# A change to a kernel

A Trainium2 kernel in raw Bass. Each change is traced through the code before it is run; then its result is given, and at the end why.

## The inputs

From the reference program:

~~~python
D_MODEL = 1024
BATCH = 1
SEQ = 512
DEPTH = 1
HEAD_DIM = 64
N_HEADS_A = 8
N_KV_A = 2
N_HEADS_B = 8
N_KV_B = 2
WIDTH_A = N_HEADS_A * HEAD_DIM
WIDTH_B = N_HEADS_B * HEAD_DIM
MIX_WIDTH = WIDTH_A + WIDTH_B
Q_BLOCK = 128
WINDOW = 128
GRID_W = 64
ROPE_THETA = 10000.0
EPS = 1e-6
D_FF = ((8 * D_MODEL + 3 * 256 - 1) // (3 * 256)) * 256
IN_COLS = (N_HEADS_A + 2 * N_KV_A + N_HEADS_B + 2 * N_KV_B) * HEAD_DIM
SPLITS = tuple(int(s) for s in np.cumsum([WIDTH_A, N_KV_A * HEAD_DIM, N_KV_A * HEAD_DIM,
                                           WIDTH_B, N_KV_B * HEAD_DIM])[:])
PLE_DIM = 256
D_POOL = D_MODEL // 2
POOL_WINDOWS = (2, 4, 8, 16)
N_POOL_GROUPS = len(POOL_WINDOWS)
POOL_GROUP_DIM = D_POOL // N_POOL_GROUPS
SB_HEADS = 8
SB_HEAD_DIM = 64
D_SB = SB_HEADS * SB_HEAD_DIM
D_FF_2 = ((8 * D_MODEL // 3 + 255) // 256) * 256
D_IN = D_POOL + 3 * D_SB + 2 * D_MODEL
RMS_EPS = 1e-6
_drawn_inputs = setup_inputs
def setup_inputs(seed=0):
    out = dict(first_inputs(seed))
    for name, value in second_inputs(seed + 1).items():
        if name != "x":
            out[name + "_2"] = value
    return out
def setup_inputs(seed=0):
    import zlib
    import numpy as np
    out = dict(_drawn_inputs(seed))
    spreads = {}
    factors = {'sink_b': 8.0,
     'norm_mix_2': 7.882,
     'pool_scale_2': 8.0,
     'norm_ffn_2': 19.236,
     'norm_ple_2': 64.0,
     'norm_final_2': 7.431,
     'p_2': 3.765,
     'w_ple_gate_2': 5.641,
     'w_ple_proj_2': 3.772}
    for name, (base, spread) in spreads.items():
        noise = np.random.default_rng([zlib.crc32(name.encode()), seed]).standard_normal(out[name].shape)
        drawn = base * np.exp(spread * noise) if base else spread * noise
        out[name] = __import__('jax').numpy.asarray(drawn.astype(out[name].dtype))
    for name, factor in factors.items():
        out[name] = (out[name] * factor).astype(out[name].dtype)
    return out
~~~

## The kernel

This version passes the check below. Parts that the changes do not touch are left out, as marked.

~~~python
D = 1024
S = 512
P = 128
KD = D // P
FF = 2816
KF = FF // P
HD = 64
NH = 8
NB = S // P
EPS = 1e-6
SCALE = HD ** -0.5
POOL_WINDOWS = (2, 4, 8, 16)
PADW = 16
# ... lines 14 to 41 left out
G_SINK = G_QN + 4
G_COLS = G_SINK + NH
C_ID, C_ONE, C_TRI, C_NEG1, C_SMASK = (P * i for i in range(5))
C_INVC = 5 * P
C1_AT = C_INVC + 4 * PADW
C_HONE, C_MASK = C1_AT, C1_AT + 2 * P
C_COSA, C_SINA, C_COSB, C_SINB = (C1_AT + 4 * P + S * i for i in range(4))
C_COLS = C_SINB + S
SINK_AT = 3 * P
ORDER1 = [5, 4, 0, 10, 1, 2, 6, 3, 7, 8, 9, 11]
LATE1 = 9
LATE_ROPE, LATE_TR, LATE_V = {9: 4, 10: 13}, 23, 25
V1 = [5, 11]
NORMED = [4, 0, 1, 2, 3]
ROPED = [c for c in ORDER1 if c not in V1]
HEAD_ROWS = [HD * (r // HD) + HD // 4 * (r % HD // 32) + (r % 16 if r % 32 < 16 else HD // 2 + r % 16) for r in range(P)]
PARTNER = [(r + 16) % 32 for r in range(32)]
ORDER2 = [*range(8, 12), *range(4, 8), *range(12, 16), *range(0, 4), *range(16, 32)]
STEPS = [(0, 2 * c + n, b, 0, NB) for c in range(NH // 2) for b in range(NB) for n in range(2)] + [
    (1, 2 * c + n, b, max(b - 1, 0), min(b + 2, NB)) for c in range(NH // 2) for b in range(NB) for n in range(2)]
def build(nc, xT, pT, weights, gains, consts, outT):
# ... lines 63 to 70 left out
    with ctx:
        def sb(name, shape, dt=f32, stack=ctx):
            return stack.enter_context(nc.sbuf_tensor(name, shape, dt))
# ... lines 74 to 80 left out
        with ExitStack() as attention:
            sb("w_hi_first", [P, 2, RAW], stack=attention)
            PT3 = sb("PT3", [P, NB, S], stack=attention)
# ... lines 84 to 92 left out
        ident = sb("ident", [P, P])
        ones = sb("ones", [P, P])
        gain = sb("gain", [P, G_COLS])
        stat = sb("stat", [P, 5, NB])
# ... lines 97 to 104 left out
        sqsum = sb("sqsum", [P, S])
        with ExitStack() as shared:
            diag = sb("diag", [P, NB, P], stack=shared)
        factors_sb = sb("factors_sb", [P, S])
        with ExitStack() as lowpart:
            h_lo = sb("h_lo", [P, KD, S], f32r, lowpart)
# ... lines 111 to 113 left out
        h_hi = sb("h_hi", [P, KD, S], f32r)
        with ExitStack() as st:
# ... lines 116 to 120 left out
            QA = sb("QA", [P, NH // 2, S], stack=st)
            QB = sb("QB", [P, NH // 2, S], stack=st)
            KA = sb("KA", [P, 2, S], stack=st)
            KB = sb("KB", [P, 2, S], stack=st)
            prob = sb("prob", [P, 3, S], stack=st)
            VA = sb("VA", [P, NB, P], stack=st)
            VB = sb("VB", [P, NB, P], stack=st)
            with ExitStack() as st2:
                c1 = sb("c1", [P, C_COLS - C1_AT], stack=st2)
            sb("c1_head", [P, C_COSA - C1_AT], stack=st)
            sb("c1_tables", [P, 4 * S], stack=st)
            PT = sb("PT", [P, 2, NB, S], stack=st)
            ysq = sb("ysq", [P, 2, S], stack=st)
            rt = sb("rt", [P, 5, S], stack=st)
# ... lines 135 to 142 left out
        with ExitStack() as st:
            with ExitStack() as st2:
                Q2 = sb("Q2", [P, 4, S], stack=st2)
                K2 = sb("K2", [P, 4, S], stack=st2)
                V2 = sb("V2", [P, NB, S], stack=st2)
# ... lines 148 to 161 left out
            GB = sb("GB", [P, KD, S], stack=st)
            UP = sb("UP", [P, 4, S], stack=st)
            inv_count = sb("inv_count", [P, 4 * PADW], stack=st)
            c2 = sb("c2", [P, 4 * P], f32r, st)
        with ExitStack() as st:
# ... lines 167 to 173 stand in the diff
        gate_ready = sem("gate_ready")
        hi_ready, lo_ready = sem("hi_ready"), sem("lo_ready")
        first_landed = [sem(f"first_landed{q}") for q in range(4)]
        first_hi, first_lo = sem("first_hi"), sem("first_lo")
        wq_landed, wq_hi_ready, wq_lo_ready = (sem(n) for n in ("wq_landed", "wq_hi_ready", "wq_lo_ready"))
        pool_done, pool_out = sem("pool_done"), sem("pool_out")
        group_done = sem("group_done")
        evac_act, evac_dve = sem("evac_act"), sem("evac_dve")
        x_landed = [sem(f"x_landed{i}") for i in range(5)]
        gain_landed, c0_landed, c1_landed, c2_landed, p_landed = (
# ... lines 184 to 192 stand in the diff
                             "pt_ready", "av_done", "ot_ready"))
        z_done, ln_done, sp_ready, sp_masked, cum_done, a_done, av2_done, ob_ready = (
            sem(n) for n in ("z_done", "ln_done", "sp_ready", "sp_masked", "cum_done", "a_done", "av2_done", "ob_ready"))
        c2_ready, sp_hi, sp_lo = sem("c2_ready"), sem("sp_hi"), sem("sp_lo")
        v2tr_done, v2_ready = sem("v2tr_done"), sem("v2_ready")
# ... lines 198 to 223 left out
        class Norm:
            def __init__(self, n, kind, before):
                self.n, self.before = n, before
# ... lines 227 to 243 left out
        n_group_a.r_bank = n_group_a.ss_bank = n_mix_pre.r_bank = n_mix_pre.ss_bank = SIDE_BANK
# ... lines 245 to 275 left out
                USED += [GROUP[phase, j + per - 1] for j in range(0, n, per)]
        assert len(USED) == N_UNITS
        block = ctx.enter_context(nc.Block())
        PT_slots = [PT[:, 0, :, :], PT[:, 1, :, :], w_raw[2][:, :].rearrange("p (k s) -> p k s", k=NB), PT3[:, :, :]]
# ... lines 280 to 285 stand in the diff
            return 4 + (s + 1) % 2
        def out_bank(c):
            return 6 if c < 7 else 5
        def roped_upto(j):
            return sum(c not in V1 for c in ORDER1[:j + 1])
# ... lines 291 to 342 left out
        def _(pool):
            def sum_squares(nm):
                if nm.before is not None:
                    pool.wait_ge(*nm.before.total(1))
                nc.gpsimd.memset(sqsum[:, :], 0.0).then_inc(nm.summed.sem, 1)
                for j in range(nm.sums - 1):
                    pool.wait_ge(*nm.squares(j + 1))
                    pool.wait_ge(*nm.summed(j + 1))
                    nc.gpsimd.tensor_tensor(sqsum[:, :], sqsum[:, :], sq[:, j % 2, :], ALU.add
                                            ).then_inc(nm.summed.sem, 1)
            def zero_masked(t):
                for at in (0, 512, 896, 1024):
                    v = t[:, at:at + P]
                    last = nc.gpsimd.affine_select(out=v, in_=v, compare_op=ALU.is_gt, fill=0.0, base=0,
# ... lines 357 to 363 stand in the diff
                pool.wait_ge(sp_ready, h + 1)
                zero_masked(E2[:, h % 2, :]).then_inc(sp_masked, 1)
            for nm in norms[7:]:
                sum_squares(nm)
        @block.tensor
        def _(pe):
            def mm(out, lhsT, rhs, start=True, stop=True, loose=False):
                return nc.tensor.matmul(out, lhsT, rhs, start=start, stop=stop, skip_group_check=loose)
            def three(bank, slot, t, hi, lo, start, stop):
                whi = (wp_hi if slot is None else w_hi[slot])[:, t * P:(t + 1) * P]
                wlo = (wp_lo if slot is None else w_lo[slot])[:, t * P:(t + 1) * P]
                mm(ps[:, bank, :], whi, hi, start, False)
                mm(ps[:, bank, :], whi, lo, False, False)
                return mm(ps[:, bank, :], wlo, hi, False, stop)
# ... lines 378 to 381 left out
            def group(slot, t0, ks, bank, hi, lo, start=True, stop=True, ready=None, hooks={}):
                for n, k in enumerate(ks):
                    if n in hooks:
                        hooks[n]()
                    if ready is not None:
# ... lines 387 to 390 left out
            def first_units(phase, u, units, ks, hi, lo, readies, before={}, per=2):
                for n, (k, ready) in enumerate(zip(ks, readies)):
                    if n in before:
                        before[n]()
# ... lines 395 to 407 left out
            def parts_of(count):
                return [count(k + 1) for k in KS]
            def unit(phase, u, j0, nchunks, ks, hi, lo, after=None, hooks={}):
                pe.wait_ge(lo_ready, u)
                for c in range(nchunks):
                    wait_bank(phase, j0 + c)
                    group(u % SLOTS, c * len(ks), ks, BANK[phase, j0 + c], hi, lo, hooks=hooks.get(j0 + c, {}))
                    if after:
                        after(j0 + c)
            def total(nm):
                if nm.before is None:
                    pe.wait_ge(c0_landed, 32)
                for src, ready, n in ((sqsum[:, :], nm.summed, nm.n), (sq[:, (nm.n - 1) % 2, :], nm.squares, nm.n)):
                    pe.wait_ge(*ready(n))
                    for b in range(NB):
                        last = mm(ps[:, nm.ss_bank, b:b + 1], src[:, b * P:(b + 1) * P], ones[:, 0:1],
                                  ready is nm.summed and b == 0, True, loose=True)
                last.then_inc(nm.total.sem, 1)
            def wide_total(nm):
                pe.wait_ge(*nm.summed(nm.sums))
# ... lines 428 to 433 stand in the diff
                    pe.wait_ge(*nm.before.factor_used)
                for b in range(NB):
                    last = spread(ps[:, nm.r_bank, b * P:(b + 1) * P], b)
                last.then_inc(nm.factor.sem, 1)
            KS = range(KD)
            def item(j):
                c = ORDER1[j]
                if c in V1:
                    pe.wait_ge(evac_act, EVAC["in1", j][1])
                    for b in range(NB):
                        last = nc.tensor.transpose(ps[:, vee_bank(j), b * P:(b + 1) * P],
                                                   y_of(j)[:, b * P:(b + 1) * P], ident[:, :])
                    last.then_inc(vtr_done, 1)
# ... lines 447 to 462 stand in the diff
                kind, h, b, k0, k1 = STEPS[2 * t]
                c = h // 2
                if t >= 2:
                    pe.wait_ge(exp_done, 2 * t - 2)
                else:
                    pe.wait_ge(evac_act, EVAC["in1", 10 + t][1])
# ... lines 469 to 474 stand in the diff
                    pe.wait_ge(v_ready, 2)
                q, k = (QA, KA) if kind == 0 else (QB, KB)
                w = (k1 - k0) * P
                at = SINK_AT - w if kind else 0
                if kind:
                    pe.wait_ge(sink_ready, 2 * (t - 16) + 2)
                for n in range(2):
                    r = slice(HD * n, HD * n + HD)
                    last = mm(ps[:, (2 * t + n) % 4, at:at + w], q[r, c, b * P:(b + 1) * P],
                              k[r, (c // 2 + n) % 2, k0 * P:k1 * P], True, kind == 0, loose=True)
                if kind:
                    for n in range(2):
                        bank = (2 * t + n) % 4
                        if b:
                            last = mm(ps[:, bank, at:at + P], ident_r[:, :], mask_r[:, 0, :], False, True, loose=True)
                        if b + 1 < NB:
                            last = mm(ps[:, bank, at + w - P:at + w], ident_r[:, :], mask_r[:, 1, :], False, True,
                                      loose=True)
                last.then_inc(s_done, 1)
            first_units("in1", 0, 1, KS, h_hi, h_lo, parts_of(n_mix_pre.lo))
            def beside(j):
                if j == 2:
                    total(n_mix_pre)
                if j == 3:
# ... lines 499 to 506 stand in the diff
                    if c:
                        pe.wait_ge(ot_ready, c)
                    else:
                        pe.wait_ge(hvar_ready, len(NORMED))
                    pe.wait_ge(pt_ready, 8 * (c + 1))
                order = ([(kb, 0, NB) for kb in range(NB)] if 2 * c < NH else
                         [(1, 0, 3), (0, 0, 2), (2, 1, 4), (3, 2, 4)])
                kb, q0, q1 = order[n]
                for g in (2 * c, 2 * c + 1):
                    r, v, kv = HD * (g % 2), (VA if g < NH else VB), (g % NH) // 4
                    part = mm(ps[r:r + HD, out_bank(c), q0 * P:q1 * P], v[:, kb, kv * HD:(kv + 1) * HD],
                              PT_slots[g % 4][:, kb, q0 * P:q1 * P], n == 0, n == len(order) - 1, loose=True)
# ... lines 519 to 521 left out
            for s, (kind, h, b, k0, k1) in enumerate(STEPS):
                if s and s % 2 == 0:
                    scores(s // 2 + 1)
# ... lines 525 to 531 left out
                for kb in range(k0, k1):
                    last = nc.tensor.transpose(ps[:, tr_bank(s), (kb - k0) * P:(kb - k0 + 1) * P],
                                               prob[:, s % 3, (kb - k0) * P:(kb - k0 + 1) * P], ident[:, :])
                last.then_inc(tr_done, 1)
                if s == 0:
                    scores(1)
# ... lines 538 to 547 left out
            first_units("out1", U_OUT1, 2, KS, h_hi, h_lo,
                        [nm.lo(k + 1) for nm in (n_group_a, n_group_b) for k in range(4)],
                        {1: total_group_b, 2: lambda: factor(n_group_b)})
            for u in range(2, UNITS_OUT1):
                unit("out1", U_OUT1 + u, 2 * u, 2, KS, h_hi, h_lo)
# ... lines 553 to 558 left out
            def ple_late(j):
                pe.wait_ge(wl_lo_ready, 1)
                wait_bank("plel", j)
                for k in range(2):
                    whi, wlo = (wl[:, j, part, k * P:(k + 1) * P] for part in range(2))
                    bank = ps[:, BANK["plel", j], :]
                    mm(bank, whi, p_hi[:, k, :], k == 0, False)
                    mm(bank, whi, p_lo[:, k, :], False, False)
                    last = mm(bank, wlo, p_hi[:, k, :], False, k == 1)
                last.then_inc(group_done, 1)
            def ffn(phase, down, u_ff, u_down, nm, mids0, wide):
                if wide:
                    first_units(phase, u_ff, 2, KS, h_hi, h_lo, parts_of(nm.lo), {KD - 1: lambda: wide_total(nm)})
                else:
                    first_units(phase, u_ff, 1, KS, h_hi, h_lo, parts_of(nm.lo))
                    unit(phase, u_ff + 1, 2, 2, KS, h_hi, h_lo, hooks={2: {3: lambda: wide_total(nm)}})
                for u in range(2, UNITS_FF):
                    unit(phase, u_ff + u, 2 * u, 2, KS, h_hi, h_lo)
# ... lines 577 to 594 left out
            def vee(i):
# ... lines 596 to 598 left out
                for b in range(NB):
                    last = nc.tensor.transpose(ps[:, 4 + i % 2, b * P:(b + 1) * P],
                                               hf[:, i % 2, b * P:(b + 1) * P], ident[:, :])
                last.then_inc(v2tr_done, 1)
            first_units("in2", U_IN2, 2, KS, h_hi, h_lo, parts_of(n_mix2.lo), {KD - 1: lambda: wide_total(n_mix2)})
            for u in range(2, 8):
                unit("in2", U_IN2 + u, 2 * u, 2, KS, h_hi, h_lo,
                     after=lambda j: vee(j - 9) if 9 <= j < 13 else None)
            def pool_map(i, bank):
# ... lines 608 to 610 left out
                mm(ps[:, bank, :], wq_hi[:, wt], pl_hi[:, i, :], True, False)
                mm(ps[:, bank, :], wq_hi[:, wt], pl_lo[:, i, :], False, False)
                mm(ps[:, bank, :], wq_lo[:, wt], pl_hi[:, i, :], False, True).then_inc(pool_done, 1)
# ... lines 614 to 637 left out
            def cumulate(h):
# ... lines 639 to 647 left out
                for kb in range(NB):
                    last = mm(Z[:, ZAT[kb]:ZAT[kb] + P], c2[:, 3 * P:4 * P], c2[:, 2 * P:3 * P], False, True,
                              loose=True)
# ... lines 651 to 679 left out
            for u in range(1, UNITS_OUT2):
                unit("out2", U_OUT2 + u, 2 * u, 2, KS, m_hi, m_lo)
            ffn("ff2", "down2", U_FF2, U_DOWN2, n_ffn2, KF, False)
            first_units("pleg", U_PLEG, 1, KS, h_hi, h_lo, parts_of(n_ple.lo))
            for u in range(1, 4):
                unit("pleg", U_PLEG + u, 2 * u, 2 if u < 3 else 1, KS, h_hi, h_lo,
                     hooks={2: {3: lambda: wide_total(n_ple)}})
            def final_part(i, src):
                for b in (2 * i, 2 * i + 1):
                    last = mm(ps[:, SUM_BANKS[i], b:b + 1], src[:, b * P:(b + 1) * P], ones[:, 0:1],
                              src is sums and b == 2 * i, True, loose=True)
# ... lines 691 to 699 left out
            for i in range(2):
                bank = ps[:, GATE_BANKS[i], half_of(i)]
                for k in KS:
                    t = slice((KD + k) * P, (KD + k + 1) * P)
                    mm(bank, w_hi[slot][:, t], h_hi[:, k, half_of(i)], k == 0, False)
                    mm(bank, w_hi[slot][:, t], h_lo[:, k, half_of(i)], False, False)
                    last = mm(bank, w_lo[slot][:, t], h_hi[:, k, half_of(i)], False, k == KD - 1)
                last.then_inc(half_done, 1)
            sums, square = sqsum[:, :], sq[:, 1, :]
# ... lines 709 to 717 left out
        def _(act):
            n_self = [0]
            def link(ins):
                n_self[0] += 1
                ins.then_inc(act_self, 1)
                act.wait_ge(act_self, n_self[0])
            def af(out, in_, func, **kw):
                return nc.scalar.activation(out, in_, func, **kw)
            def split(u):
                slot, width = u % SLOTS, tiles_of(u)
                act.wait_ge(*landed(u))
                af(w_hi[slot][:, 0:width * P], w_raw[slot][:, 0:width * P], ACT.Copy).then_inc(hi_ready, 1)
# ... lines 730 to 735 left out
            def guess(nm):
                act.wait_ge(*nm.var(1))
                link(af(stat[:, 1, :], stat[:, 0, :], ACT.Ln))
                af(stat[:, 2, :], stat[:, 1, :], ACT.Exp, scale=-0.5).then_inc(nm.guess.sem, 1)
            def high_one(nm, dst, k, n0):
                act.wait_ge(*nm.f32(k + 1))
                af(dst[:, n0 + k, :], hf[:, k % 2, :], ACT.Copy).then_inc(nm.hi.sem, 1)
            def high(nm, dst, n0=0):
                for k in range(nm.n):
                    high_one(nm, dst, k, n0)
            def late_part(nm, name, k):
                af(h_hi[:, k, :], X[:, k, :], ACT.Copy, scale=gcol(name, k)).then_inc(nm.hi.sem, 1)
                square(nm, k, X[:, k, :])
            def wide_guess(nm):
                act.wait_ge(*nm.var(1))
                link(af(hf[:, 1, :], hf[:, 0, :], ACT.Ln, scale=-2.0))
                af(hf[:, 1, :], hf[:, 1, :], ACT.Exp, scale=-0.5).then_inc(nm.guess.sem, 1)
            tables(LN_EXP)
            act.dma_start(gain[:, :], gains[:, :]).then_inc(gain_landed, 16)
            act.dma_start(ident[:, :], consts[:, C_ID:C_ID + P]).then_inc(c0_landed, 16)
            act.dma_start(ones[:, :], consts[:, C_ONE:C_ONE + P]).then_inc(c0_landed, 16)
            act.wait_ge(gain_landed, 16)
            for k in range(KD):
                if k < 2 or k % 2 == 0:
                    act.wait_ge(x_landed[k if k < 2 else k // 2 + 1], 16)
                af(h_hi[:, k, :], X[:, k, :], ACT.Copy, scale=gcol("norm_mix_pre", k)).then_inc(n_mix_pre.hi.sem, 1)
                if k % 2 == 0:
                    act.wait_ge(first_landed[k // 2], 16)
                    af(quarter(w_hi[0], k // 2), quarter(w_raw[0], k // 2), ACT.Copy).then_inc(first_hi, 1)
                if k == 0:
                    act.dma_start(c1[:, :], consts[:, C1_AT:]).then_inc(c1_landed, 16)
# ... lines 767 to 772 left out
            af(p_hi[:, :, :], hf[:, :, :], ACT.Copy).then_inc(p_hi_ready, 1)
            def vee_block(j, b):
                c = ORDER1[j]
                v = af((VA if c == 5 else VB)[:, b, :], ps[:, vee_bank(j), b * P:(b + 1) * P], ACT.Copy,
                       scale=stat[:, 3, b:b + 1])
                if b == NB - 1:
                    v.then_inc(v_ready, 1)
            def finish(j):
                c = ORDER1[j]
                if c in V1:
                    act.wait_ge(vtr_done, V1.index(c) + 1)
                    act.wait_ge(*n_mix_pre.root(1))
                    for b in range(NB):
# ... lines 786 to 793 stand in the diff
                    k = KA if c == 4 else KB
                    act.wait_ge(roped, ROPED.index(c) + 1)
                    for i in range(2):
                        last = af(k[HD * (1 - i):HD * (2 - i), 1, :], k[HD * i:HD * i + HD, 0, :], ACT.Copy)
                    last.then_inc(keys_ready, 1)
            act.wait_ge(c0_landed, 32)
            act.wait_ge(c1_landed, 16)
            af(ident_r[:, :], ident[:, :], ACT.Copy).then_inc(masks_ready, 1)
            af(mask_r[:, :, :], c1[:, C_MASK - C1_AT:C_MASK - C1_AT + 2 * P].rearrange("p (m c) -> p m c", m=2),
               ACT.Copy).then_inc(masks_ready, 1)
            def evacuate(j):
                c = ORDER1[j]
                act.wait_ge(group_done, GROUP["in1", j])
                if j == LATE1:
                    act.wait_ge(p_lo_ready, 1)
                if c in NORMED:
                    n = NORMED.index(c)
                    if n >= 2:
                        act.wait_ge(hsum_done, n - 1)
                    af(ysq[:, n % 2, :], ps[:, BANK["in1", j], :], ACT.Square).then_inc(ysq_ready, 1)
                af(y_of(j), ps[:, BANK["in1", j], :], ACT.Copy).then_inc(evac_act, 1)
            for j in range(11):
                if j in (3, 5, 7, 9):
                    split(j // 2 + 2)
                evacuate(j)
                if j == 10:
                    split(UNITS_IN1 + 1)
                if j == 1:
                    split(2)
                if j == 2:
                    guess(n_mix_pre)
                    finish(0)
# ... lines 826 to 833 stand in the diff
                act.wait_ge(tr_done, s + 1)
                if c >= 2 and s % 8 == 0:
                    act.wait_ge(av_done, c - 1)
                n = k1 - k0
                af(PT_slots[(2 * c + s % 2) % 4][:, k0:k1, b * P:(b + 1) * P],
                   ps[:, tr_bank(s), 0:n * P].rearrange("p (b c) -> p b c", b=n), ACT.Copy).then_inc(pt_ready, 1)
            def copy_out(c):
                act.wait_ge(av_done, c + 1)
                af(OT[:, c, :], ps[:, out_bank(c), :], ACT.Copy).then_inc(ot_ready, 1)
# ... lines 843 to 845 left out
            for s, (kind, h, b, k0, k1) in enumerate(STEPS):
# ... lines 847 to 850 left out
                at = SINK_AT + 1 - w if kind else 0
                af(prob[:, s % 3, 0:w], ps[:, s % 4, at:at + w], ACT.Exp, bias=nmax[:, s:s + 1],
# ... lines 853 to 861 left out
                if LATE_V <= s < LATE_V + NB:
# ... lines 863 to 867 left out
                if NORM_A_STEP + 10 <= s < NORM_A_STEP + 14:
                    high_one(n_group_a, h_hi, s - (NORM_A_STEP + 10), 0)
# ... lines 870 to 878 left out
            high(n_group_b, h_hi, 4)
            split(U_OUT1 + 2)
            act.wait_ge(wp_landed, 16)
            af(wp_hi[:, 0:RAW // 2], wp_raw[:, 0:RAW // 2], ACT.Copy).then_inc(wp_hi_ready, 1)
            af(wl[:, :, 0, :], wp_raw[:, RAW // 2:RAW].rearrange("p (c x) -> p c x", c=4), ACT.Copy
               ).then_inc(wp_hi_ready, 1)
            for j in range(KD):
                act.wait_ge(group_done, GROUP["out1", j])
                square(n_mix_post, j, ps[:, j % 4, :])
                af(F1[:, j, :], ps[:, j % 4, :], ACT.Copy).then_inc(evac_act, 1)
# ... lines 889 to 891 left out
            def ple_out(phase, j):
                act.wait_ge(group_done, GROUP[phase, j])
                af(PP[:, j + 4 * (phase == "plel"), :], ps[:, BANK[phase, j], :], ACT.Copy).then_inc(evac_act, 1)
# ... lines 895 to 904 left out
            def ffn(phase, u_ff, mids0, nm, wide):
                for i in range(KF // 2):
# ... lines 907 to 911 left out
                    for c in range(2):
                        act.wait_ge(prod_ready, mids0 + 2 * i + 1 + c)
                        af(mid_hi[:, 2 * i + c, :], hf[:, c, :], ACT.Copy).then_inc(prod_hi, 1)
# ... lines 915 to 923 left out
            def down1(j):
                square(n_ffn_post, j, ps[:, j % 2, :])
                af(F[:, j, :], ps[:, j % 2, :], ACT.Copy).then_inc(evac_act, 1)
# ... lines 927 to 940 left out
            def finish_vee(i):
                act.wait_ge(v2tr_done, i + 1)
                af(V2[:, :, i * P:(i + 1) * P], ps[:, 4 + i % 2, :].rearrange("p (b c) -> p b c", b=NB),
                   ACT.Copy).then_inc(v2_ready, 1)
            for u in range(2, 8):
                split(U_IN2 + u + 2)
                if u == 3:
                    act.wait_ge(wq_landed, 16)
                    af(wq_hi[:, :], wq_raw[:, :], ACT.Copy).then_inc(wq_hi_ready, 1)
                if u == 2:
                    act.wait_ge(c2_landed, 32)
                    af(c2[:, 0:3 * P], E2[:, 0, 0:3 * P], ACT.Copy).then_inc(c2_ready, 1)
                    af(c2[:, 3 * P:4 * P], ident[:, :], ACT.Copy).then_inc(c2_ready, 1)
# ... lines 954 to 957 left out
            def copy_ob(c):
                act.wait_ge(av2_done, c + 1)
                af(OB[:, c, :], ps[:, 7, :], ACT.Copy).then_inc(ob_ready, 1)
            def pl_high(i):
                act.wait_ge(pooled, i + 1)
                af(pl_hi[:, i, :], UP[:, i, :], ACT.Copy).then_inc(pl_hi_ready, 1)
# ... lines 964 to 967 left out
            def ya_high(i):
                act.wait_ge(pool_out, i + 1)
                act.wait_ge(group_done, GROUP["in2", 31])
                af(h_hi[:, i, :], UP[:, i, :], ACT.Copy).then_inc(ya_hi, 1)
            act.wait_ge(c2_ready, 2)
            for i in range(NH // 2):
# ... lines 974 to 976 left out
                for n in range(2):
# ... lines 978 to 980 left out
                    af(e, e, ACT.Ln, bias=1.0).then_inc(ln_done, 1)
                for n in range(2):
                    act.wait_ge(sp_masked, 2 * i + n + 1)
                    af(E2_hi[:, n, :], E2[:, n, :], ACT.Copy).then_inc(sp_hi, 1)
# ... lines 985 to 987 left out
                af(A2[:, 0, :], Z2[0], ACT.Exp).then_inc(a_done, 1)
                act.wait_ge(cum_done, 2 * i + 2)
                af(A2[:, 1, :], Z2[1], ACT.Exp).then_inc(a_done, 1)
# ... lines 991 to 994 left out
            def yb_high(i):
                act.wait_ge(ob_ready, i + 1)
                act.wait_ge(group_done, GROUP["in2", 31])
                af(h_hi[:, 4 + i, :], OB[:, i, :], ACT.Copy).then_inc(yb_hi, 1)
# ... lines 999 to 1010 left out
            for j in range(KD):
                act.wait_ge(merged, j + 1)
                af(m_hi[:, j, :], GB[:, j, :], ACT.Copy).then_inc(m_hi_ready, 1)
# ... lines 1014 to 1047 left out
            def half_guess(i):
                b = slice(2 * i, 2 * i + 2)
                act.wait_ge(*n_final.var(i + 1))
                link(af(stat[:, 1, b], stat[:, 0, b], ACT.Ln))
                af(stat[:, 2, b], stat[:, 1, b], ACT.Exp, scale=-0.5).then_inc(n_final.guess.sem, 1)
# ... lines 1053 to 1065 left out
        def _(dve):
# ... lines 1067 to 1071 left out
            def link(ins):
                dve.wait_ge(dve_self, mark(ins))
            def tt(out, a, b, op):
                return nc.vector.tensor_tensor(out, a, b, op)
            def ts(out, a, s1, op0, s2=None, op1=None):
                return (nc.vector.tensor_scalar(out, a, s1, s2, op0, op1) if op1 is not None
                        else nc.vector.tensor_scalar(out, a, s1, None, op0))
            def stt(out, a, s, b, op0, op1):
                return nc.vector.scalar_tensor_tensor(out=out, in0=a, scalar=s, in1=b, op0=op0, op1=op1)
# ... lines 1081 to 1087 left out
            def refine(out, v, r0):
                link(stt(out, v, -0.5, r0, ALU.mult, ALU.mult))
                link(tt(out, out, r0, ALU.mult))
                return stt(out, out, 1.5, r0, ALU.add, ALU.mult)
            def variance(nm, width=D):
                dve.wait_ge(*nm.total(1))
                ts(stat[:, 0, :], ps[:, nm.ss_bank, 0:NB], 1.0 / width, ALU.mult, EPS, ALU.add
                   ).then_inc(nm.var.sem, 1)
            def wide_factors(nm):
                dve.wait_ge(*nm.total(1))
                ts(hf[:, 0, :], ps[:, nm.ss_bank, :], -0.5 / D, ALU.mult, -0.5 * EPS, ALU.add).then_inc(nm.var.sem, 1)
                dve.wait_ge(*nm.guess(1))
                link(tt(hf[:, 0, :], hf[:, 0, :], hf[:, 1, :], ALU.mult))
                link(tt(hf[:, 0, :], hf[:, 0, :], hf[:, 1, :], ALU.mult))
                stt(factors_sb[:, :], hf[:, 0, :], 1.5, hf[:, 1, :], ALU.add, ALU.mult).then_inc(nm.f32.sem, 1)
                dve.wait_ge(*nm.f32(1))
            def factors(nm):
                dve.wait_ge(*nm.guess(1))
                refine(stat[:, 3, :], stat[:, 0, :], stat[:, 2, :]).then_inc(nm.root.sem, 1)
            def apply_one(nm, src, name, dst_hi, dst_lo, k, n0):
                if k < nm.n:
# ... lines 1109 to 1112 left out
                    stt(hf[:, k % 2, :], src[:, k, :], gcol(name, k), ps[:, nm.r_bank, :], ALU.mult, ALU.mult
# ... lines 1114 to 1121 left out
            def late_low(nm, name, k):
                dve.wait_ge(*nm.hi(k + 1))
                stt(h_lo[:, k, :], X[:, k, :], gcol(name, k), h_hi[:, k, :].bitcast(f32), ALU.mult, ALU.subtract
                    ).then_inc(nm.lo.sem, 1)
            def scaled(bank, out, scale=None):
                if scale is None:
                    return tt(out, bank, factors_sb[:, :], ALU.mult)
                return stt(out, bank, scale, factors_sb[:, :], ALU.mult, ALU.mult)
            def apply_post(nm, f, name, added, late, late_name, u_split):
                dve.wait_ge(*nm.factor(1))
                for k in range(KD + 1):
                    if k < KD:
# ... lines 1134 to 1136 left out
                        stt(step, f[:, k, :], gcol(name, k), ps[:, R_BANK, :], ALU.mult, ALU.mult
# ... lines 1138 to 1140 left out
                    if k < KD:
                        dve.wait_ge(*nm.f32(k + 1))
                        tt(X[:, k, :], X[:, k, :], step, ALU.add).then_inc(x_new[0], 1)
# ... lines 1144 to 1150 left out
                        ).then_inc(first_lo, 1)
            split(1)
            dve.wait_ge(p_hi_ready, 1)
            low(p_lo[:, :, :], hf[:, :, :], p_hi[:, :, :]).then_inc(p_lo_ready, 1)
            split(2)
# ... lines 1156 to 1164 stand in the diff
                dve.wait_ge(*n_mix_pre.factor(1))
                for at in (C_COSB - C1_AT, C_SINB - C1_AT):
                    last = tt(c1[:, at:at + S], c1[:, at:at + S], ps[:, SIDE_BANK, :], ALU.mult)
                last.then_inc(n_mix_pre.f32.sem, 1)
# ... lines 1169 to 1174 stand in the diff
                    return
                normed, key = c in NORMED, c in (4, 10)
                cos, sin = (at - C1_AT for at in ((C_COSA, C_SINA) if normed else (C_COSB, C_SINB)))
# ... lines 1178 to 1205 stand in the diff
                if part == 0:
                    dve.wait_ge(evac_act, EVAC["in1", j][1])
                    late_marks[j] = mark(swapped(crossed, y_of(j)))
                elif part == 1:
                    stt(straight, y_of(j), SCALE, c1[:, C_COSB - C1_AT:C_COSB - C1_AT + S], ALU.mult, ALU.mult)
                elif part == 2:
                    dve.wait_ge(dve_self, late_marks[j])
                    late_marks[j] = mark(stt(crossed, crossed, SCALE, c1[:, C_SINB - C1_AT:C_SINB - C1_AT + S],
                                             ALU.mult, ALU.mult))
                else:
                    dve.wait_ge(dve_self, late_marks[j])
# ... lines 1217 to 1224 stand in the diff
                    split(j // 2 + 2)
                if j == 2:
                    scale_tables()
            def negmax(s):
# ... lines 1229 to 1232 left out
                at, end = (SINK_AT - (k1 - k0) * P, SINK_AT + 1) if kind else (0, S)
                nc.vector.tensor_reduce(nmax[:, s:s + 1], ps[:, s % 4, at:end], AX.X, ALU.max,
# ... lines 1235 to 1238 left out
            for s, (kind, h, b, k0, k1) in enumerate(STEPS):
                w = (k1 - k0) * P
                dve.wait_ge(exp_done, s + 1)
                if s + 4 < 64 and STEPS[s + 4][0]:
                    at = G_SINK + STEPS[s + 4][1]
                    nc.vector.tensor_copy(ps[:, s % 4, SINK_AT:SINK_AT + 1], gain[:, at:at + 1]).then_inc(sink_ready, 1)
                link(nc.vector.reciprocal(rden[:, s:s + 1], den[:, s:s + 1]))
                ts(prob[:, s % 3, 0:w], prob[:, s % 3, 0:w], rden[:, s:s + 1], ALU.mult).then_inc(pn_ready, 1)
                negmax(s + 2)
                for j, at in LATE_ROPE.items():
                    for part in range(4):
                        if s == at + 2 * part:
# ... lines 1251 to 1255 left out
                if NORM_A_STEP + 9 <= s < NORM_A_STEP + 14:
                    apply_one(n_group_a, OT[:, 0:4, :], "group_norm_a", h_hi, h_lo, s - (NORM_A_STEP + 9), 0)
            variance(n_group_b, 4 * P)
            factors(n_group_b)
            apply(n_group_b, OT[:, 4:8, :], "group_norm_b", h_hi, h_lo, 4)
# ... lines 1261 to 1271 left out
            def ffn(phase, u_ff, mids0, nm, wide):
                wide_factors(nm)
                for i in range(KF // 2):
# ... lines 1275 to 1281 left out
                    for c in range(2):
# ... lines 1283 to 1288 left out
                        tt(hf[:, c, :], hf[:, c, :], sq[:, c, :], ALU.mult).then_inc(prod_ready, 1)
# ... lines 1290 to 1300 left out
            def chunk2(j):
# ... lines 1302 to 1304 left out
                dst = (K2[:, j, :] if j < 4 else Q2[:, j - 4, :] if j < 8 else hf[:, j % 2, :] if j < 12 else
                       UP[:, j - 12, :] if j < 16 else (GA if j < 24 else GB)[:, j % 8, :])
                scaled(ps[:, BANK["in2", j], :], dst, SCALE if 4 <= j < 8 else None).then_inc(evac_dve, 1)
# ... lines 1308 to 1317 left out
            def pool_group(g):
# ... lines 1319 to 1322 left out
                while step < w:
                    dst = hf[:, n % 2, :]
                    nc.vector.tensor_copy(dst[:, 0:step], src[:, 0:step])
                    link(tt(dst[:, step:S], src[:, step:S], src[:, 0:S - step], ALU.add))
                    src, step, n = dst, 2 * step, n + 1
                tmp = hf[:, n % 2, 0:PADW]
                link(tt(tmp, src[:, 0:PADW], inv_count[:, g * PADW:(g + 1) * PADW], ALU.mult))
# ... lines 1330 to 1336 left out
            def softplus(h):
                dve.wait_ge(ln_done, h + 1)
                e = E2[:, h % 2, :]
                stt(e, Z2[h % 2], 0.0, e, ALU.max, ALU.add).then_inc(sp_ready, 1)
# ... lines 1341 to 1358 left out
            for j in range(4):
                dve.wait_ge(ya_hi, j + 1)
                low(h_lo[:, j, :], UP[:, j, :], h_hi[:, j, :]).then_inc(ya_lo, 1)
            for i in range(4):
                dve.wait_ge(yb_hi, i + 1)
                low(h_lo[:, 4 + i, :], OB[:, i, :], h_hi[:, 4 + i, :]).then_inc(yb_lo, 1)
            for j in range(KD):
                dve.wait_ge(sig_ready, j // 2 + 1)
                dve.wait_ge(group_done, GROUP["bra", j])
                tt(GA[:, j, :], GA[:, j, :], ps[:, j % 4, :], ALU.mult).then_inc(evac_dve, 1)
                if j % 4 == 3:
                    split(U_BRA + j // 4 + 2)
            for j in range(KD):
                dve.wait_ge(sig_ready, 4 + j // 2 + 1)
                dve.wait_ge(group_done, GROUP["brb", j])
                tt(GB[:, j, :], GB[:, j, :], ps[:, j % 4, :], ALU.mult).then_inc(evac_dve, 1)
                dve.wait_ge(evac_dve, EVAC["brb", j][1])
                tt(GB[:, j, :], GB[:, j, :], GA[:, j, :], ALU.add).then_inc(merged, 1)
# ... lines 1377 to 1380 left out
            for j in range(KD):
                dve.wait_ge(group_done, GROUP["out2", j])
                tt(X[:, j, :], X[:, j, :], ps[:, j % 4, :], ALU.add).then_inc(evac_dve, 1)
# ... lines 1384 to 1389 left out
            for j in range(KD):
# ... lines 1391 to 1393 left out
                tt(X[:, j, :], X[:, j, :], ps[:, j % 2, :], ALU.add).then_inc(evac_dve, 1)
# ... lines 1395 to 1403 left out
            def gate_out(j):
                dve.wait_ge(gate_ready, j + 1)
                link(tt(hf[:, j % 2, :], hf[:, j % 2, :], PP[:, j, :], ALU.mult))
                tt(X[:, j, :], X[:, j, :], hf[:, j % 2, :], ALU.add).then_inc(x_new[1], 1)
# ... lines 1408 to 1418 left out
            def half_gate_out(i):
# ... lines 1420 to 1422 left out
                tt(X[:, KD - 1, h], X[:, KD - 1, h], hf[:, 1, h], ALU.add).then_inc(half_added, 1)
            def half_variance(i):
                b = slice(2 * i, 2 * i + 2)
                dve.wait_ge(*n_final.total(i + 1))
                ts(stat[:, 0, b], ps[:, SUM_BANKS[i], b], 1.0 / D, ALU.mult, EPS, ALU.add).then_inc(n_final.var.sem, 1)
            def half_factors(i):
                b = slice(2 * i, 2 * i + 2)
                dve.wait_ge(*n_final.guess(i + 1))
                refine(stat[:, 3, b], stat[:, 0, b], stat[:, 2, b]).then_inc(n_final.root.sem, 1)
            def half_apply(i, k0, k1):
                dve.wait_ge(*n_final.factor(i + 1))
                for k in range(k0, k1):
                    stt(OUT[:, k, half_of(i)], X[:, k, half_of(i)], gcol("norm_final_2", k),
                        ps[:, FACTOR_BANKS[i], 0:HALF], ALU.mult, ALU.mult).then_inc(out_ready, 1)
# ... lines 1437 to 1476 left out
def pack(ts, per):
    import numpy as np
    ts = ts.reshape(-1, per, P, P).transpose(0, 2, 1, 3).reshape(-1, P, per * P)
# ... lines 1480 to 1483 left out
def kernel(**inputs):
# ... lines 1485 to 1489 left out
    columns = [P * c + r for c in range(12) for r in (range(P) if c in V1 else HEAD_ROWS)]
# ... lines 1491 to 1527 left out
~~~

## The check

Each version is built for the chip and then run in the instruction-level simulator with its race detector on. The run must end, and the outputs must be finite and agree with the reference within bounds. A version can fail by a data race, a semaphore race, a deadlock, NaN or inf, wrong values, a read of memory that it has not written, or a refusal by the build. The simulator fills memory that was never written with NaN and refuses most reads of bytes that still belong to an earlier tile.

## Change 1, to the kernel above

~~~diff
--- before.py
+++ after.py
@@ -167,7 +167,7 @@
             OUT = sb("OUT", [P, KD, S], stack=st)
         ps = ctx.enter_context(nc.psum_tensor("ps", [P, 8, S], f32))
         R_BANK, SS_BANK, STEP_BANK = 4, 5, 6
-        EPS_BANK, HSUM_BANK, SIDE_BANK = 3, 6, 7
+        SPREAD_BANK, HSUM_BANK, SIDE_BANK = 3, 6, 7
         raw_landed = [sem(f"raw_landed{i}") for i in range(SLOTS)]
         wp_landed, wp_hi_ready, wp_lo_ready, wl_lo_ready = (
             sem(n) for n in ("wp_landed", "wp_hi_ready", "wp_lo_ready", "wl_lo_ready"))
@@ -184,9 +184,9 @@
             sem(n) for n in ("gain_landed", "c0_landed", "c1_landed", "c2_landed", "p_landed"))
         p_hi_ready, p_lo_ready = sem("p_hi_ready"), sem("p_lo_ready")
         dve_self, act_self = sem("dve_self"), sem("act_self")
-        ysq_ready, hsum_done, hvar_ready, hguess_ready, v_ready, eps_diag, eps_ready = (
+        ysq_ready, hsum_done, hvar_ready, hguess_ready, hroot_ready, hspread, v_ready = (
             sem(n) for n in ("ysq_ready", "hsum_done", "hvar_ready", "hguess_ready",
-                             "v_ready", "eps_diag", "eps_ready"))
+                             "hroot_ready", "hspread", "v_ready"))
         vtr_done, roped, keys_ready = sem("vtr_done"), sem("roped"), sem("keys_ready")
         masks_ready, s_done, nmax_ready, exp_done, pn_ready, tr_done, pt_ready, av_done, ot_ready = (
             sem(n) for n in ("masks_ready", "scores_done", "negmax_ready", "exp_done", "prob_normed", "transposed",
@@ -280,6 +280,9 @@
         y_last = [sq[:, 1, :], hf[:, 0, :], hf[:, 1, :], sq[:, 0, :]]
         def y_of(j):
             return PP[:, j, :] if j < KD else y_last[j - KD]
+        def head_stat(i, n):
+            return rt[:, 4, 32 * n + 8 * i:32 * n + 8 * i + 8]
+        eps_columns = rt[:, 4, S - 8:S]
         def vee_bank(j):
             return 4 if j < LATE1 else SIDE_BANK
         def tr_bank(s):
@@ -357,7 +360,6 @@
                                                    pattern=[[1, P]], channel_multiplier=-1)
                 return last
             sum_squares(n_mix_pre)
-            pool.wait_ge(hvar_ready, len(NORMED))
             for nm in norms[1:7]:
                 sum_squares(nm)
             for h in range(NH):
@@ -428,6 +430,14 @@
                 mm(ps[:, nm.ss_bank, :], ones[:, :], sqsum[:, :]).then_inc(nm.total.sem, 1)
             def spread(out, b):
                 return nc.tensor.transpose(out, stat[:, 3, b:b + 1].to_broadcast([P, P]), ident[:, :])
+            def spread_heads(n):
+                pe.wait_ge(hroot_ready, n + 1)
+                if n:
+                    pe.wait_ge(roped, ROPED.index(NORMED[n - 1]) + 1)
+                for b in range(NB):
+                    columns = head_stat(3, n)[:, 2 * b:2 * b + 2].unsqueeze(2).to_broadcast([P, 2, HD])
+                    last = nc.tensor.transpose(ps[:, SPREAD_BANK, b * P:(b + 1) * P], columns, ident[:, :])
+                last.then_inc(hspread, 1)
             def factor(nm):
                 pe.wait_ge(*nm.root(1))
                 if nm.before is not None:
@@ -447,16 +457,15 @@
                     return
                 if c in NORMED:
                     n = NORMED.index(c)
-                    if n:
-                        pe.wait_ge(hvar_ready, n)
-                    else:
+                    if n == 0:
                         pe.wait_ge(c1_landed, 16)
                     pe.wait_ge(ysq_ready, n + 1)
-                    mm(ps[:, HSUM_BANK, :], c1[:, C_HONE - C1_AT:C_HONE - C1_AT + P], ysq[:, n % 2, :]
-                       ).then_inc(hsum_done, 1)
-            def eps_row():
-                pe.wait_ge(eps_diag, 1)
-                mm(ps[:, EPS_BANK, :], ones[:, :], rt[:, 4, :]).then_inc(eps_ready, 1)
+                    at = C_HONE - C1_AT
+                    for b in range(NB):
+                        o = 8 * n + 2 * b
+                        last = mm(ps[:, HSUM_BANK, o:o + 2], ysq[:, n % 2, b * P:(b + 1) * P], c1[:, at:at + P:HD],
+                                  n == 0 and b == 0, True, loose=True)
+                    last.then_inc(hsum_done, 1)
             def scores(t):
                 if t >= 32:
                     return
@@ -469,6 +478,8 @@
                 if kind == 0 and b == 0:
                     pe.wait_ge(roped, roped_upto(ORDER1.index(c)))
                     pe.wait_ge(keys_ready, 1)
+                if t == 1:
+                    pe.wait_ge(roped, ROPED.index(NORMED[-1]) + 1)
                 if t == 16:
                     pe.wait_ge(roped, len(ROPED))
                     pe.wait_ge(keys_ready, 2)
@@ -499,8 +510,10 @@
                     factor(n_mix_pre)
                 for i in (0, 1) if j == 2 else (j - 1,) if j <= LATE1 else ():
                     item(i)
+                if j >= 2 and j - 2 <= LATE1 and ORDER1[j - 2] in NORMED:
+                    spread_heads(NORMED.index(ORDER1[j - 2]))
             for u in range(1, UNITS_IN1):
-                unit("in1", u, 2 * u, 2, KS, h_hi, h_lo, after=beside, hooks={3: {3: eps_row}, 11: {4: lambda: scores(0)}})
+                unit("in1", u, 2 * u, 2, KS, h_hi, h_lo, after=beside, hooks={11: {4: lambda: scores(0)}})
             pe.wait_ge(v_ready, 1)
             def weighted(c, n):
                 if n == 0:
@@ -786,8 +799,9 @@
                         vee_block(j, b)
                 elif c in NORMED:
                     act.wait_ge(hvar_ready, NORMED.index(c) + 1)
-                    link(af(rt[:, 3, :], rt[:, 2, :], ACT.Ln))
-                    af(rt[:, 3, :], rt[:, 3, :], ACT.Exp, scale=-0.5).then_inc(hguess_ready, 1)
+                    n = NORMED.index(c)
+                    link(af(head_stat(1, n), head_stat(0, n), ACT.Ln))
+                    af(head_stat(2, n), head_stat(1, n), ACT.Exp, scale=-0.5).then_inc(hguess_ready, 1)
             def swap_keys(j):
                 c = ORDER1[j]
                 if c in (4, 10):
@@ -826,8 +840,8 @@
                     finish(1)
                 if 3 <= j <= LATE1:
                     finish(j - 1)
-                if 3 <= j <= LATE1:
-                    swap_keys(j - 2)
+                if 4 <= j <= LATE1:
+                    swap_keys(j - 3)
             def copy_pt(s):
                 kind, h, b, k0, k1 = STEPS[s]
                 c = s // 8
@@ -1156,9 +1170,8 @@
             dve.wait_ge(c0_landed, 32)
             variance(n_mix_pre)
             dve.wait_ge(*n_mix_pre.var(1))
-            for b in range(NB):
-                last = ts(rt[:, 4, b * P:(b + 1) * P], ident[:, :], stat[:, 0, b:b + 1], ALU.mult, EPS, ALU.mult)
-            last.then_inc(eps_diag, 1)
+            for n in range(2):
+                ts(eps_columns[:, n:8:2], stat[:, 0, :], EPS, ALU.mult)
             factors(n_mix_pre)
             dve.wait_ge(c1_landed, 16)
             def scale_tables():
@@ -1169,6 +1182,11 @@
                 dve.wait_ge(*n_mix_pre.f32(1))
             def swapped(out, y):
                 return nc.vector.stream_shuffle(out, y, PARTNER)
+            def finish_normed(j):
+                c = ORDER1[j]
+                dve.wait_ge(hspread, NORMED.index(c) + 1)
+                dst, scale = (KA[:, 0, :], 1.0) if c == 4 else (QA[:, c, :], SCALE)
+                stt(dst, y_of(j), scale, ps[:, SPREAD_BANK, :], ALU.mult, ALU.mult).then_inc(roped, 1)
             def rope(j):
                 c = ORDER1[j]
                 if c in V1:
@@ -1178,28 +1196,30 @@
                 at = G_KN if key else G_QN
                 scale, scale_rot = ((gain[:, at:at + 1], gain[:, at + 2:at + 3]) if normed else
                                     (1.0, 1.0) if key else (SCALE, SCALE))
-                i_roped = ROPED.index(c)
-                if i_roped:
-                    dve.wait_ge(roped, i_roped)
+                before = ORDER1[j - 1] if ORDER1[j - 1] in NORMED else None
+                if before is None and j > 1:
+                    dve.wait_ge(roped, ROPED.index(c))
                 straight, crossed = rt[:, 0, :], rt[:, 1, :]
                 if normed:
-                    dve.wait_ge(hsum_done, NORMED.index(c) + 1)
-                    stt(rt[:, 2, :], ps[:, HSUM_BANK, :], 1.0 / HD, sqsum[:, :], ALU.mult, ALU.add
+                    n = NORMED.index(c)
+                    dve.wait_ge(hsum_done, n + 1)
+                    stt(head_stat(0, n), ps[:, HSUM_BANK, 8 * n:8 * n + 8], 1.0 / HD, eps_columns, ALU.mult, ALU.add
                         ).then_inc(hvar_ready, 1)
                 dve.wait_ge(evac_act, EVAC["in1", j][1])
                 m = mark(swapped(crossed, y_of(j)))
                 stt(straight, y_of(j), scale, c1[:, cos:cos + S], ALU.mult, ALU.mult)
                 dve.wait_ge(dve_self, m)
                 link(stt(crossed, crossed, scale_rot, c1[:, sin:sin + S], ALU.mult, ALU.mult))
+                if before is not None:
+                    finish_normed(j - 1)
                 out = y_of(j)
-                dst = ((KA if normed else KB)[:, 0, :] if key else (QA[:, c, :] if normed else QB[:, c - 6, :]))
                 if not normed:
+                    dst = KB[:, 0, :] if key else QB[:, c - 6, :]
                     tt(dst, straight, crossed, ALU.add).then_inc(roped, 1)
                     return
                 link(tt(out, straight, crossed, ALU.add))
-                dve.wait_ge(hguess_ready, NORMED.index(c) + 1)
-                link(refine(rt[:, 4, :], rt[:, 2, :], rt[:, 3, :]))
-                stt(dst, out, 1.0 if key else SCALE, rt[:, 4, :], ALU.mult, ALU.mult).then_inc(roped, 1)
+                dve.wait_ge(hguess_ready, n + 1)
+                refine(head_stat(3, n), head_stat(0, n), head_stat(2, n)).then_inc(hroot_ready, 1)
             def late_rope(j, part):
                 i_roped = ROPED.index(ORDER1[j])
                 straight, crossed = rt[:, 0, :], rt[:, 1, :]
@@ -1217,8 +1237,6 @@
                     tt(QB[:, ORDER1[j] - 6, :], straight, crossed, ALU.add).then_inc(roped, 1)
                     dve.wait_ge(roped, i_roped + 1)
             late_marks = {}
-            dve.wait_ge(eps_ready, 1)
-            link(nc.vector.tensor_copy(sqsum[:, :], ps[:, EPS_BANK, :]))
             for j in range(1, LATE1):
                 rope(j)
                 if j % 2 == 0:
~~~

### Trace

1. Hunks in order.
 - EPS_BANK (bank 3) becomes SPREAD_BANK.
 - eps_diag and eps_ready go; hroot_ready and hspread come.
 - `head_stat(i, n)` and `eps_columns` are cut from `rt[:, 4, :]`.
 - The pool loses `wait_ge(hvar_ready, len(NORMED))`.
 - PE gains `spread_heads`, writing bank 3.
 - `item` loses `pe.wait_ge(hvar_ready, n)` and writes two-column matmuls into bank 6. `eps_row` goes.
 - `scores(1)` gains a roped wait, and `beside` calls `spread_heads`.
 - ACT's guess moves to 8-column slices, and `swap_keys` comes one trip later.
 - DVE writes eps_columns, and `rope` defers its last product to `finish_normed` in the next rope.

2. Slices. `head_stat` starts at 32n+8i, so its last is n=4, i=3: 152 to 159. `eps_columns` is 504 to 511, so nothing overlaps. Column 2b+n of eps_columns gets stat[:,0,b]·EPS, which matches the bank 6 columns `o = 8*n + 2*b`. Are eps_columns visible to the first `stt`? No link follows them directly, but `factors` runs `refine`, whose links wait on later DVE instructions of the in-order queue. This closes.

3. Values of the new sums. `ysq` block b is stationary, [128, 128 tokens]; the moving operand is columns 0 and 64 of the head-ones block, [128, 2]. The result is tokens by heads. HEAD_ROWS keeps each row inside its 64-row head. Only n=0, b=0 has start set; the Trainium skill's PSUM page says that clears the whole bank's bits, and later matmuls without it overwrite where the bit is clear. Columns 0 to 39 are disjoint, so the values are right.

4. `spread_heads`: its operand [P,2,HD] repeats each head's column 64 times. The transpose puts head m//64 on row m, token on the free axis, as `stt(dst, y_of(j), scale, ps[:, SPREAD_BANK, :], ...)` needs. The dimensions give 128 stationary columns, 128 moving columns and 128 fp32 of output per block. The builder's own shape test is not printed.

5. Could the order deadlock? The normed chunks sit at j=1,2,4,5,7, and `beside` spreads at j=3,4,6,7,9.
 - First trip: `spread_heads(0)` needs hroot_ready 1, from rope(1), which needs hsum_done 1 (after chunk 2) and hguess 1 (ACT j=2). rope(2) posts hvar 2 before its `finish_normed` wait on hspread 1, so ACT's finish(2) advances.
 - Middle: rope(5) needs hsum_done 4, from item(5) after chunk 6, just before spread_heads(2). That spread needs hroot 3 from rope(4) and roped >= 2, already met in rope(3).
 - Last: rope(8) needs hspread 5, after chunk 9, which needs hroot 5 from rope(7), fed by item(7) after chunk 8. `split(4)` for chunks 8 and 9 follows rope(4), not rope(8), and `split(5)` for chunks 10 and 11 follows rope(6).
 ACT's swap_keys(1) at j=4 waits for roped 1, met after chunk 3; swap_keys(3) at j=6 waits for roped 3, fed by spread_heads(1) after chunk 4. No cycle appears.

6. The roped count: rope(2) posts 1, rope(3) posts 2 and 3, rope(5) posts 4, rope(6) posts 5 and 6, rope(8) posts 7 and 8. rope(4) waits for 3 and rope(7) for 6, both exact. Where `before` is set, the earlier tt that read straight and crossed was linked, so the dropped roped wait is covered.

7. Pool: does the early memset of sqsum overtake a reader? `sum_squares` waits on `nm.before.total(1)`, posted after PE's read of sqsum, and the DVE reads of sqsum are gone. The Norm instances are in lines left out; `before` being the previous norm is the printed pattern.

8. Bank 3. `spread_heads(n)` waits until the previous finish_normed has read it, by roped. `scores(0)` writes banks 0 and 1; `scores(1)` writes 2 and 3 and now waits for roped 7, the last finish_normed. The in1 bank map is left out; the removed eps_row wrote bank 3 in the middle of chunk 3.

9. Bank 6: does anything still order PE's write for normed chunk n against DVE's read for normed chunk n-1? The removed `pe.wait_ge(hvar_ready, n)` did. The columns differ, but the bank and all four quadrants are the same. The PSUM page says TensorE writing and VectorE reading one bank and quadrant at once raises PSUM_COLLISION, even at disjoint columns, so disjoint columns do not excuse it.

10. Test each n against other waits.
 - n=2: item(4) runs after chunk 5, and spread_heads(1) after chunk 4 waited for hroot 2, posted after rope(2)'s read. Ordered.
 - n=4: item(7) after chunk 8; spread_heads(3) after chunk 7 waited for hroot 4, after rope(5)'s read. Ordered.
 - n=1: item(2) runs after chunk 3, before `spread_heads(0)` in the same `beside`. Its wait is ysq_ready 2, posted by ACT's evacuate(2), ahead of ACT's hvar wait in finish(1). The preceding `factor(n_mix_pre)` waits on root, which DVE posts in `factors` before it enters rope(1). Neither implies that rope(1) has read bank 6.
 - n=3: item(5) runs after chunk 6, before spread_heads(2). ysq_ready 4 comes from evacuate(5), ahead of finish(4); the unit's lo_ready comes from split(3) after rope(2). Neither follows rope(4)'s read.

11. Can n=1 really coincide? DVE posts root, passes c1_landed, and issues the `stt` on bank 6. PE, released by that same root, does four transposes and then item(2) into bank 6. No semaphore separates the two. PE itself saw c1_landed at item(1), which does not help DVE's read to finish.

12. Weighed: arithmetic, counts, deadlock and bank 3 close. What remains is bank 6, with two pairs unordered by the printed waits: hsum 1 against rope(1)'s read, and hsum 3 against rope(4)'s read. Column separation preserves values, so a failure would be reported as a PSUM bank conflict; the doubt is whether the detector judges by bank and by order or only by bytes or actual overlap. The forecast is a data race.

Verdict before the run: it fails with a data race (chance of passing: 36 in 100).

### Result

The version was refused by the build.

~~~text
AssertionError: matmul: the stationary operand (lhsT) lowers to [[2560, 128], [1, 2], [0, 64]], which must be a [K, M] pattern with exactly one free dimension (got 3 dims including the partition dim); slice or rearrange lhsT so its free dims merge (the compiler back end: "RHS AP can only have one free dimension")
  line 516, in _: unit("in1", u, 2 * u, 2, KS, h_hi, h_lo, after=beside, hooks={11: {4: lambda: scores(0)}})
  line 418, in unit: after(j0 + c)
  line 514, in beside: spread_heads(NORMED.index(ORDER1[j - 2]))
  line 439, in spread_heads: last = nc.tensor.transpose(ps[:, SPREAD_BANK, b * P:(b + 1) * P], columns, ident[:, :])
~~~

## Trying a fix

The build rejects the stationary operand of the transpose in `spread_heads`. Its pattern is [[2560, 128], [1, 2], [0, 64]]: 2560 is the 5 * 512 row of `rt`, [1, 2] steps over the two head columns `2 * b` and `2 * b + 1`, and [0, 64] repeats each HD times. A step of 1 followed by a step of 0 cannot merge into one free dimension. The added line `columns = head_stat(3, n)[:, 2 * b:2 * b + 2].unsqueeze(2).to_broadcast([P, 2, HD])` set this off. The repair has to give every transpose one free dimension and still fill both 64-row halves. One transpose per head does so, from a single column broadcast to [P, HD] into rows HD * g onward. No extra buffer is needed. The strided `c1[:, at:at + P:HD]` has one free dimension and stands.

~~~diff
--- before.py
+++ after.py
@@ -436,6 +436,8 @@
                     pe.wait_ge(roped, ROPED.index(NORMED[n - 1]) + 1)
                 for b in range(NB):
-                    columns = head_stat(3, n)[:, 2 * b:2 * b + 2].unsqueeze(2).to_broadcast([P, 2, HD])
-                    last = nc.tensor.transpose(ps[:, SPREAD_BANK, b * P:(b + 1) * P], columns, ident[:, :])
+                    for g in range(2):
+                        column = head_stat(3, n)[:, 2 * b + g:2 * b + g + 1].to_broadcast([P, HD])
+                        last = nc.tensor.transpose(ps[HD * g:HD * g + HD, SPREAD_BANK, b * P:(b + 1) * P],
+                                                   column, ident[:, :])
                 last.then_inc(hspread, 1)
             def factor(nm):
~~~

Each operand now lowers to one zero-step dimension of 64, the form that `spread` already uses with 128. The outputs start at partitions 0 and 64, as in `weighted`, and `hspread` still rises once per `spread_heads(n)`. The new risk is the builder's rule for a transpose into the upper half. The larger risk is hidden until now: steps 9 to 11 leave bank 6 writes unordered against `rope` reads, which a detector that judges by bank would report. Chance of passing: 42 in 100.

The patched version was refused by the build.

~~~text
DOES NOT COMPILE: (Matmult: I-720)Source Kernel "kernel:"File "kernel.py",line 440 [INTERNAL_ERROR] [NCC_IBIR151] PSUM partition on transpose matrix multiplication outputs must be 0, got partition 64 instead!
[cut]
~~~

### A second try, on top of the first

The first fault is gone: no shape is refused any more. The first patch fell short, because it put a transpose where none may go. The message names partition 64 on kernel line 440, where a transpose output must start at 0; that is the g = 1 half at HD * g. One free dimension and a start at 64 are both needed, so a plain matmul has to replace the transpose: one column repeated HD times against `ident` leaves value times 1.0, and `weighted` already puts matmuls at row 64. Only b == 0 starts each half; later blocks find clear bits and overwrite. Step 10 also leaves bank 6 open for n = 1 and 3, since the change dropped `pe.wait_ge(hvar_ready, n)`. That wait returns, as the dropped line was itself a fault.

~~~diff
--- before.py
+++ after.py
@@ -438,6 +438,6 @@
                     for g in range(2):
                         column = head_stat(3, n)[:, 2 * b + g:2 * b + g + 1].to_broadcast([P, HD])
-                        last = nc.tensor.transpose(ps[HD * g:HD * g + HD, SPREAD_BANK, b * P:(b + 1) * P],
-                                                   column, ident[:, :])
+                        last = mm(ps[HD * g:HD * g + HD, SPREAD_BANK, b * P:(b + 1) * P], column, ident[:, :],
+                                  b == 0, True, loose=True)
                 last.then_inc(hspread, 1)
             def factor(nm):
@@ -460,5 +460,7 @@
                 if c in NORMED:
                     n = NORMED.index(c)
-                    if n == 0:
+                    if n:
+                        pe.wait_ge(hvar_ready, n)
+                    else:
                         pe.wait_ge(c1_landed, 16)
                     pe.wait_ge(ysq_ready, n + 1)
~~~

A plain matmul in fp32 may start at row 64, and its single nonzero product keeps the fp32 value. Both halves together fill the 128 rows, and one start per half covers four disjoint blocks. The restored wait closes no cycle: `rope` posts hvar before it waits for hspread, and hsum n precedes item n + 1. What remains is a build rule for the zero-step operand in a plain matmul, or a race in left-out lines. Chance of passing: 77 in 100.

The patched version passed the check.

The run confirms that the build takes matmuls from partition 64 and that the sums agree; it was not run on a chip. "has to replace the transpose" is too strong: a transpose of 128 written-out columns would start at 0. That the dropped wait "was itself a fault" is not proven, as no run tested that line alone. The patch cures the refusal, but takes back the removal of the wait for every n above 0, although step 10 finds it unneeded for n = 2 and 4.

## Why change 1 failed

The rule that decides the case is the builder's own: the stationary operand of a plain matmul or transpose must lower, once the free dimensions that can merge have merged, to one partition dimension and exactly one free dimension, so a repeat nested inside a step over two columns is refused. Before the change these lines were safe because the head sums came from a full 128-column block of `c1`, and the only broadcast stationary operand in the printed lines, the one in `spread`, repeated a single column.

The first try showed a second rule, also the build's: an fp32 transpose on PE writes PSUM from partition 0. A plain matmul in fp32 is free of it, which is how `weighted` reaches its upper rows. Against `ident` such a matmul puts the same values in the same places as the transpose would, and the run agreed within the bounds of the check.

A third point rests on the Trainium skill's PSUM page, not on a message. Two engines have to be kept apart by bank and quadrant. In bank 6 `pe.wait_ge(hvar_ready, n)` did that, and the last patch restores it.

On a chip. The build refuses this version, so no program exists and nothing reaches a chip.

The trace in hindsight. Step 4 holds the miss, though what it counts is true. It quoted the `[P,2,HD]` operand, counted "128 stationary columns" and left the builder's test as not printed. Step 12 then took the element count for legality; the [step, count] pairs were never written down. The neighbouring `spread`, with its single broadcast column, showed an accepted form, and the new operand had one free dimension more. Whether PE accepts two was the question to ask.

The forecast rested on steps 9 to 12. Their reading of the order holds: without `pe.wait_ge(hvar_ready, n)`, nothing printed orders bank 6 for n=1 and n=3. The patched version has that wait again, so whether the checker would have reported its absence was never run; both earlier versions were refused by the build, before any race could be looked for.

Step 12 is wrong where it says that what remains is bank 6. The builder's test that step 4 left open remained too, so the verdict named the wrong kind of failure.

To carry over. When a broadcast view becomes the stationary operand of a matmul or transpose, write out its [step, count] pairs and check that the free dimensions merge into one; the right number of columns is not enough. When the work is then split over partitions, check where each output may start: an fp32 transpose on PE into PSUM starts at partition 0.
